# A change to a kernel

A Trainium2 kernel in raw Bass. Each change is traced through the code before it is run; then its result is given, and at the end why.

## The inputs

From the reference program:

~~~python
D_MODEL = 1024
BATCH = 1
SEQ = 256
DEPTH = 4
N_MIXERS = 3
N_MEM = 256
GRID_W = 64
HEAD_DIM = 64
ROPE_THETA = 10000.0
LN_EPS = 1e-5
RMS_EPS = 1e-6
MASK_VALUE = -1e30
FNET_GROUPS = 4
GQA_Q_HEADS = D_MODEL // HEAD_DIM
GQA_KV_HEADS = GQA_Q_HEADS // 4
Q_BLOCK = 128
DIL_PAIRS = ((128, 1), (512, 4), (2048, 16))
DIL_GROUPS = len(DIL_PAIRS)
DIL_HEADS = D_MODEL // HEAD_DIM
DIL_WIDTH = DIL_GROUPS * DIL_HEADS * HEAD_DIM
MEM_HEADS = 4
MEM_WIDTH = MEM_HEADS * HEAD_DIM
BRANCH_WIDTH = D_MODEL
INNER = BRANCH_WIDTH + MEM_WIDTH
TAIL = INNER + MEM_WIDTH
COLS_A = TAIL
COLS_B = GQA_Q_HEADS * HEAD_DIM + 2 * GQA_KV_HEADS * HEAD_DIM + TAIL
COLS_C = 3 * DIL_WIDTH + TAIL
N_LAYERS_A = (DEPTH + 2) // 3
N_LAYERS_B = (DEPTH + 1) // 3
N_LAYERS_C = DEPTH // 3
DEEPNORM_ALPHA = (2.0 * DEPTH) ** 0.25
DEEPNORM_BETA = (8.0 * DEPTH) ** -0.25
DEPTH_2 = 2
CHUNK = 128
D_MIX = D_MODEL
GMLP_HEADS = 4
GMLP_HEAD_DIM = 64
GMLP_W = GMLP_HEADS * GMLP_HEAD_DIM
SSD_HEADS = 6
def setup_inputs(seed=0):
    out = dict(first_inputs(seed))
    for name, value in second_inputs(seed + 1).items():
        if name != "x":
            out[name + "_2"] = value
    return out
def setup_inputs(seed=0):
    import zlib
    import numpy as np
    out = dict(_drawn_inputs(seed))
    spreads = {}
    factors = {'mem': 2.999,
     'w_mem_kv': 2.778,
     'q_norm_g': 8.0,
     'k_norm_g': 8.0,
     'gmlp_v_norm_g_2': 21.351,
     'gmlp_b_s_2': 8.0,
     'ssd_conv_b_2': 2.865,
     'ssd_norm_g_2': 4.023,
     'mla_q_norm_g_2': 8.0,
     'mla_kv_norm_g_2': 8.0,
     'final_norm_g_2': 22.465,
     'norm_mlp_g_2': 2.864}
    for name, (base, spread) in spreads.items():
        noise = np.random.default_rng([zlib.crc32(name.encode()), seed]).standard_normal(out[name].shape)
        drawn = base * np.exp(spread * noise) if base else spread * noise
        out[name] = __import__('jax').numpy.asarray(drawn.astype(out[name].dtype))
    for name, factor in factors.items():
        out[name] = (out[name] * factor).astype(out[name].dtype)
    return out
~~~

## The kernel

This version passes the check below. Parts that the changes do not touch are left out, as marked.

~~~python
from contextlib import ExitStack
import numpy as np
import concourse.bass as bass
from concourse import mybir
F32 = mybir.dt.float32
F32R = mybir.dt.float32r
I32 = mybir.dt.int32
ACT = mybir.ActivationFunctionType
ALU = mybir.AluOpType
AX = mybir.AxisListType
P = 128
S = 256
NB = S // P
D = 1024
KT = D // P
# ... lines 16 to 18 left out
BIG = 3.0e38
# ... lines 20 to 25 left out
PROBS = 4
# ... lines 27 to 75 left out
    pairs = [p for p0, p1, _, _ in MIRRORED for p in range(p0, p1)]
# ... lines 77 to 110 left out
def build(nc, A, out):
    _, n_kept = constants()
    with ExitStack() as ctx:
# ... lines 114 to 118 left out
        h_both = sb("h_both", [P, KT, 2, S], F32R)
        h_hi, h_lo = h_both[:, :, 0, :], h_both[:, :, 1, :]
# ... lines 121 to 138 left out
        split_t = sb("split_t", [P, 2, 512])
# ... lines 140 to 142 left out
        banks_all = ctx.enter_context(nc.psum_tensor("bank", [P, 8, 512], F32))
        bank = [banks_all[:, i, :] for i in range(8)]
# ... lines 145 to 151 left out
        class Steps:
# ... lines 153 to 156 left out
            def at(self, key):
                return self.order.setdefault(key, len(self.order) + 1)
            def after(self, key):
                return self.sem, self.at(key)
            def next(self, key):
                self.made += 1
                assert self.at(key) == self.made, (key, self.at(key), self.made)
                self.unit[key] = len(units) - 1
                return 1
        every = []
        product_done = Steps("product_done")
        act_read = Steps("act_read")
        dve_read = Steps("dve_read")
        tiles_read = Steps("tiles_read")
# ... lines 171 to 186 left out
        h_rounded = Steps("h_rounded")
        h_ready = Steps("h_ready")
# ... lines 189 to 243 left out
        left = {}
# ... lines 245 to 327 left out
        def col(nm, l):
            at, n = col_at[nm]
            return col_b[:, at + l * n:at + (l + 1) * n]
# ... lines 331 to 341 left out
        LAYER_NAMES = [f"{k}{j}" for k, j in LAYERS] + [("d0", "mix")]
# ... lines 343 to 377 left out
        def turn_bank(nxt, b, j):
            return (1, 3, 6, 7)[j] if nxt == "a1" and b == 1 else 4 + j
# ... lines 380 to 391 left out
        def _(pe):
            def unit(source):
                u = len(units)
                units.append(source)
                pe.wait_ge(w_split.sem, w_split.at(u))
                slot, (_, kts, n) = u % SPLIT_SLOTS, source
                return u, [w[:, slot, 0:kts * n].rearrange("p (k n) -> p k n", k=kts) for w in (w_hi, w_lo)]
            def mm3(o, lhs, rhs, start, stop):
                nc.tensor.matmul(o, lhs[0], rhs[0], start=start, stop=False)
                nc.tensor.matmul(o, lhs[0], rhs[1], start=False, stop=False)
                return nc.tensor.matmul(o, lhs[1], rhs[0], start=False, stop=stop)
            def hT(k, b=None):
                cols = slice(0, S) if b is None else slice(b * P, (b + 1) * P)
                return h_hi[:, k, cols], h_lo[:, k, cols]
            def rT(k, b=None):
                cols = slice(0, S) if b is None else slice(b * P, (b + 1) * P)
                return r_hi[:, k, cols], r_lo[:, k, cols]
            def feature_half(key, b, source, half, reader):
                if half == 0:
                    if b in left:
                        pe.wait_ge(*left[b])
                    left[b] = reader.after(key)
                    open_unit[key] = unit(source)
                u, w = open_unit[key]
                for k in range(KT):
                    i = mm3(bank[b][:, half * S:(half + 1) * S], [a[:, k, half * P:(half + 1) * P] for a in w], hT(k), k + half == 0, k + half == KT)
                if half == 1:
                    i.then_inc(product_done.sem, product_done.next(key))
                    unit_done[u] = key
            def feature_major(key, b, source, act, reader=act_read, hidden=None, between=None):
                if b in left:
                    pe.wait_ge(*left[b])
                left[b] = reader.after(key)
                o = bank[b]
                u, w = unit(source)
                _, kts, n = source
                tiles = n // P
                step = kts if hidden is None else 2
                for k0 in range(0, kts, step):
                    if hidden is not None:
                        pe.wait_ge(h_ready.sem, h_ready.at((hidden, k0 // 2)))
                    for m in range(tiles):
                        for k in range(k0, k0 + step):
                            i = mm3(o[:, m * S:(m + 1) * S], [a[:, k, m * P:(m + 1) * P] for a in w], act(k),
                                    k + m == 0, k == kts - 1 and m == tiles - 1)
# ... lines 437 to 440 left out
            def token_major(keys, banks, sources, act, reader=act_read, hidden=None, opened=True, closed=True, between=None, midway=None):
                for b in range(NB):
                    if opened and banks[b] in left:
                        pe.wait_ge(*left[banks[b]])
                    left[banks[b]] = reader.after(keys[b])
                o = [bank[banks[b]] for b in range(NB)]
                k0 = 0
                for s, source in enumerate(sources):
# ... lines 449 to 451 left out
                    for k2, b in [(k2, b) for k2 in range(0, kts, step) for b in range(NB)]:
                        last_unit = s == len(sources) - 1
                        for k in range(k2, k2 + step):
                            if hidden is not None and b == 0 and k % 2 == 0:
                                pe.wait_ge(h_ready.sem, h_ready.at((hidden, (k0 + k) // 2)))
                            i = mm3(o[b][:, 0:n], act(k0 + k, b), [a[:, k, :] for a in w],
# ... lines 458 to 469 left out
            def transposes(key, b, ins, reader, width=P):
                if b in left:
                    pe.wait_ge(*left[b])
                left[b] = reader.after(key)
# ... lines 474 to 477 left out
            def hidden_from_rows(L, b0):
                for b in range(NB):
                    for j in range(4):
                        if b == 0:
# ... lines 482 to 484 left out
                            left[b0 + j] = (tiles_scaled if j % 2 else tiles_read).after((L, "zt", j))
# ... lines 486 to 492 left out
                        if b == NB - 1:
                            i.then_inc(product_done.sem, product_done.next((L, "zt", j)))
            def turn_rows(L, b, js=range(4)):
                for j in js:
# ... lines 497 to 503 left out
                    left[n_b] = (tiles_scaled if b == 0 and j != 1 else tiles_read).after((L, "zt", b, j))
                    for k in (2 * j, 2 * j + 1):
                        i = nc.tensor.transpose(bank[n_b][:, k % 2 * P:(k % 2 + 1) * P], z[:, b, k * P:(k + 1) * P], ident)
                    i.then_inc(product_done.sem, product_done.next((L, "zt", b, j)))
            def turn_last(L, b, js):
                for j in js:
# ... lines 510 to 513 left out
                    if b == 0:
                        if 4 + j in left:
                            pe.wait_ge(*left[4 + j])
                        left[4 + j] = (tiles_scaled if j % 2 else tiles_read).after((L, "zt", j))
# ... lines 518 to 520 left out
                    if b == 1:
                        i.then_inc(product_done.sem, product_done.next((L, "zt", j)))
            def turn_x(L, j):
                pe.wait_ge(*left[4 + j])
                left[4 + j] = act_read.after(("x", j))
# ... lines 526 to 529 left out
            def chunk_by_halves(before, L, keys, banks, sources, reader):
                opened = []
                for b in range(NB):
                    if banks[b] in left:
                        pe.wait_ge(*left[banks[b]])
                    left[banks[b]] = reader.after(keys[b])
                    for kh in range(2):
                        if b == 0:
                            opened.append(unit(sources[kh]))
                        u, (hi, lo) = opened[kh]
                        for k in range(4):
                            if k % 2 == 0:
                                pe.wait_ge(h_ready.sem, h_ready.at((L, b, 2 * kh + k // 2)))
                            m = mm3(bank[banks[b]][:, :], hT(4 * kh + k, b), (hi[:, k, :], lo[:, k, :]), kh + k == 0, kh == 1 and k == 3)
                        if kh == 1:
                            m.then_inc(product_done.sem, product_done.next(keys[b]))
                            unit_done[u] = keys[b]
                        elif b == 1:
                            m.then_inc(product_done.sem, product_done.next(("unit", u)))
                            unit_done[u] = ("unit", u)
                        else:
                            turn_rows(before, 1)
            def stream_tiles(L, added, n):
                for j in (2 * n, 2 * n + 1):
                    if 4 + j in left:
                        pe.wait_ge(*left[4 + j])
                    left[4 + j] = tiles_read.after((L, "zt", j))
                    for b in range(NB):
                        pe.wait_ge(dve_read.sem, dve_read.at((*added, n, b)))
                        for m in range(2):
                            k = 2 * j + m
                            i = nc.tensor.transpose(bank[4 + j][:, m * S + b * P:m * S + (b + 1) * P], x[:, b, k * P:(k + 1) * P], ident)
                    i.then_inc(product_done.sem, product_done.next((L, "zt", j)))
            def residual(L, n, bs=range(NB)):
                for b in bs:
                    if 2 * n + b in left:
                        pe.wait_ge(*left[2 * n + b])
                    if (n, b) == (1, 0):
                        left[2 * n + b] = rows_normal_v.after((L, 0))
                    elif (n, b) == (0, 1) and L == LAYER_NAMES[len(LAYERS) - 1]:
                        left[2 * n + b] = rows_normal_v.after((L, 1))
                    else:
                        left[2 * n + b] = rows_normal.after((L, b, n))
# ... lines 573 to 576 left out
            def out_unit(L, i, n, k0, kts, bs=range(NB), turned=None):
# ... lines 578 to 580 left out
                for b in bs:
                    for k in range(kts):
                        if n == 0 and b == 0 and k % 2 == 0:
                            pe.wait_ge(r_ready.sem, r_ready.at((L, (k0 + k) // 2)))
                        m = mm3(bank[2 * n + b][:, :], rT(k0 + k, b), [a[:, k, :] for a in w], False, k0 + k == 7)
# ... lines 586 to 600 left out
            left[0] = act_read.after(("cols", "a"))
# ... lines 602 to 608 left out
            left[4] = act_read.after(("mem", "k"))
            units.append(rows_of(A["w_mem_kv"], 0, KT, 0, MEM_W))
            first = [w[:, 0, 0:KT * MEM_W].rearrange("p (k n) -> p k n", k=KT) for w in (w_hi, w_lo)]
            for kh in range(2):
# ... lines 613 to 616 left out
                for m in range(2):
                    for k in range(4 * kh, 4 * kh + 4):
                        i = mm3(bank[4][:, m * S:(m + 1) * S], [a[:, k, m * P:(m + 1) * P] for a in first], rT(k), k + m == 0, k == KT - 1 and m == 1)
            i.then_inc(product_done.sem, product_done.next(("mem", "k")))
            unit_done[0] = ("mem", "k")
            u, w = unit(rows_of(A["w_mem_kv"], 0, KT, MEM_W, MEM_W))
            if 5 in left:
                pe.wait_ge(*left[5])
            left[5] = act_read.after(("mem", "v"))
# ... lines 626 to 633 left out
            for li, (kind, j) in enumerate(LAYERS):
# ... lines 635 to 642 left out
                if kind == "a":
                    w = A["w_in_a"][j]
                    def spectrum():
                        if j == 0:
                            pe.wait_ge(consts_loaded, 32)
                            pe.wait_ge(tables_split.sem, tables_split.at("lo"))
                        for g, b in [(g, b) for g in range(4) for b in range(NB)] if j == 0 else [(g, b) for b in range(NB) for g in range(4)]:
# ... lines 650 to 653 left out
                            if j == 1:
                                pe.wait_ge(h_ready.sem, h_ready.at((L, b, g)))
# ... lines 656 to 1058 left out
            for l in range(2):
# ... lines 1060 to 1084 left out
                def row_broadcast():
                    for b in range(NB):
                        pe.wait_ge(row_scales.sem, row_scales.at(((L, "mix"), b)))
# ... lines 1088 to 1252 left out
                     (lambda pair: stream_tiles((L, "mix"), ("d0", "dn"), 1) if pair == 0 else None))
# ... lines 1254 to 1304 left out
                stream_tiles((L, "mlp"), (L, "wo"), 0)
                mix_out(1, 1, (1,))
                def up(e):
                    for u in range(2):
# ... lines 1309 to 1315 left out
                        for k0 in range(0, KT, step):
                            if e + u == 0:
                                pe.wait_ge(h_ready.sem, h_ready.at(((L, "mlp"), k0 // 2)))
                            for m in range(2):
                                o = bank[2 * u + m]
                                for k in range(k0, k0 + step):
                                    hi, lo = [a[:, k, m * P:(m + 1) * P] for a in w]
# ... lines 1323 to 1325 left out
                                stream_tiles((L, "mlp"), (L, "wo"), 1)
# ... lines 1327 to 1344 left out
        def _(sp):
            def load_unit(u):
# ... lines 1347 to 1350 left out
                else:
                    for part in range(2):
                        sp.dma_start(dst[:, :, part * n // 2:(part + 1) * n // 2], source[:, :, part, :]).then_inc(w_loaded[u % RAW_SLOTS], 16)
# ... lines 1354 to 1408 left out
        def _(act):
            def round_unit(u):
# ... lines 1411 to 1414 left out
                nc.scalar.activation(w_hi[:, u % SPLIT_SLOTS, 0:kts * n], w_raw[:, u % RAW_SLOTS, 0:kts * n], ACT.Copy).then_inc(w_rounded.sem, w_rounded.next(u))
            def round_weights(key, ahead=SPLIT_SLOTS):
                for u in range(w_rounded.made, min(N_UNITS, product_done.unit[key] + 1 + ahead)):
                    round_unit(u)
            def evac(key, dst, src, func=ACT.Copy, scale=1.0, bias=0.0, ahead=SPLIT_SLOTS):
                round_weights(key, ahead)
                act.wait_ge(product_done.sem, product_done.at(key))
                args = {} if func == ACT.Copy else {"bias": bias}
                nc.scalar.activation(dst, src, func, scale=scale, **args).then_inc(act_read.sem, act_read.next(key))
            def flat2(a):
                return a.rearrange("p a b -> p (a b)")
            def hidden_hi(L, nxt, tiles, tiles_there):
                for j in range(4):
                    act.wait_ge(tiles_there.sem, tiles_there.at((L, "zt", j)))
                    nc.scalar.activation(h_hi[:, 2 * j:2 * j + 2, :], tiles[:, j % 2, :].rearrange("p (m s) -> p m s", m=2), ACT.Copy)\
                        .then_inc(h_rounded.sem, h_rounded.next((nxt, j)))
            def half_hi(nxt, b, j, there):
                act.wait_ge(there.sem, there.made if there is tiles_scaled else there.at((L, "zt", b, j)))
                nc.scalar.activation(h_hi[:, 2 * j:2 * j + 2, b * P:(b + 1) * P], kept_pair(nxt, j)[:, :, b * P:(b + 1) * P], ACT.Copy).then_inc(h_rounded.sem, h_rounded.next((nxt, b, j)))
            def normal_rows(L, b, n):
                act.wait_ge(row_stats.sem, row_stats.at((L, b)))
                nc.scalar.activation(z[:, b, n * 512:(n + 1) * 512], bank[2 * n + b][:, :], ACT.Identity,
                                     scale=S_(8 + b, 1), bias=S_(10 + b, 1)).then_inc(rows_normal.sem, rows_normal.next((L, b, n)))
            def spectrum(L, j, g):
                round_weights((L, "f1", g, 0), 1)
                act.wait_ge(product_done.sem, product_done.at((L, "f1", g, 0)))
                o = bank[f1_bank(j, g, 0)][:, 0:2 * HALF].rearrange("p (s k) -> p s k", s=2)
                nc.scalar.activation(spectra[:, 0, g, 0, :, :], o[:, :, 0:P], ACT.Copy)
                nc.scalar.activation(spectra[:, 0, g, 1, :, :], o[:, :, P:0:-1], ACT.Copy).then_inc(spectrum_read.sem, spectrum_read.next((L, "f1", g, 0)))
            def hidden_halves_hi(L, nxt, gain, shift):
                fourier = nxt[0] == "a"
                normal_rows(L, 0, 0)
                for j in (0, 2, 3):
# ... lines 1448 to 1450 left out
                    act.wait_ge(product_done.sem, product_done.at((L, "zt", 0, j)))
                    for m in range(2):
                        k = 2 * j + m
                        ins = nc.scalar.activation(kept_pair(nxt, j)[:, m, 0:P], bank[4 + j][:, m * P:(m + 1) * P], ACT.Identity,
                                                   scale=gain[:, k:k + 1], bias=shift[:, k:k + 1])
                    ins.then_inc(tiles_scaled.sem, tiles_scaled.next((L, "zt", 0, j)))
                    half_hi(nxt, 0, j, tiles_scaled)
                    if j == 0:
                        half_hi(nxt, 0, 1, tiles_read)
                        round_weights((L, "zt", 1, 0), 1)
# ... lines 1461 to 1463 left out
                for j in range(4):
                    if fourier:
                        for g in ((0, 1), (2,), (3,), ())[j]:
                            spectrum(nxt, 1, g)
                    half_hi(nxt, 1, j, tiles_read)
            for j in range(4):
                act.wait_ge(product_done.sem, product_done.at(("mem", "t", j)))
                nc.scalar.activation(flat2(r_hi[:, 2 * j:2 * j + 2, :]), bank[4 + j][:, :], ACT.Copy).then_inc(split_hi.sem, split_hi.next(("mem", j)))
            act.wait_ge(w_loaded[0], 16)
            nc.scalar.activation(w_hi[:, 0, 0:UNIT // 2], w_raw[:, 0, 0:UNIT // 2], ACT.Copy).then_inc(first_rounded.sem, first_rounded.next(0))
            nc.scalar.activation(w_hi[:, 0, UNIT // 2:], w_raw[:, 0, UNIT // 2:], ACT.Copy).then_inc(w_rounded.sem, w_rounded.next(0))
            evac(("cols", "a"), col_a[:], bank[0][:, 0:N_COL_A], ahead=0)
            round_unit(1)
            for b, n in BY_SCALAR:
# ... lines 1478 to 1481 left out
                nc.scalar.activation(z[:, b, n * 512:(n + 1) * 512], x_in[:, b, n * 512:(n + 1) * 512], ACT.Identity,
                                     scale=S_(8 + b, 1), bias=S_(10 + b, 1)).then_inc(rows_normal.sem, rows_normal.next(("in", b, n)))
            evac(("mem", "k"), flat2(mkT[:, :, :]), bank[4][:, :], ahead=0)
            gain, shift = ln_cols(0)
            for j, what in ((1, "scaled"), (0, "hi"), (1, "hi"), (3, "scaled"), (2, "hi"), (3, "hi")):
                if what == "scaled":
                    act.wait_ge(product_done.sem, product_done.at(("in", "zt", j)))
                    for m in range(2):
                        k, half = 2 * j + m, slice(m * S, (m + 1) * S)
                        ins = nc.scalar.activation(kept_pair("a0", j)[:, m, :].rearrange("p (a b c) -> p a b c", a=4, b=4), bank[j][:, half].rearrange("p (c b a) -> p a b c", a=4, b=4), ACT.Identity, scale=gain[:, k:k + 1], bias=shift[:, k:k + 1])
                    ins.then_inc(tiles_scaled.sem, tiles_scaled.next(("in", "zt", j)))
                else:
                    there = tiles_scaled if j % 2 else tiles_read
                    act.wait_ge(there.sem, there.at(("in", "zt", j)))
                    nc.scalar.activation(h_hi[:, 2 * j:2 * j + 2, :], kept_pair("a0", j), ACT.Copy).then_inc(h_rounded.sem, h_rounded.next(("a0", j)))
# ... lines 1497 to 1501 left out
            nc.scalar.activation(ident_r[:], ident, ACT.Copy).then_inc(tables_rounded.sem, tables_rounded.next(0))
            round_weights(("a0", "qm"), 1)
            for li, (kind, j) in enumerate(LAYERS):
# ... lines 1505 to 1507 left out
                if kind == "a":
# ... lines 1509 to 1523 left out
                    def sines(t):
# ... lines 1525 to 1529 left out
                        nc.scalar.activation(sine_sums(t), sums[:, :, N_COS:S], ACT.Copy).then_inc(sines_read.sem, sines_read.next((L, "f2", t)))
# ... lines 1531 to 1621 left out
                else:
# ... lines 1623 to 1683 left out
                    def v_section(vh, turned, before):
                        for i in range(6):
                            heads("v", vh, i, turned=(turned, 2) if i == before else None)
                            if i % 2:
                                if (vh, i) == (1, 1):
                                    act.wait_ge(product_done.sem, product_done.at((L, "ao", 1)))
                                for b in range(NB):
# ... lines 1691 to 1693 left out
                                    nc.scalar.activation(cv[:, b, i // 2, :], bank[C_BANK["v", vh, i // 2, b]][:, :], ACT.Copy).then_inc(values_read.sem, values_read.next(key))
# ... lines 1695 to 1698 left out
                    for n, u in enumerate(C_EARLY_GATES):
                        heads("gates", n, turned=(1, 2) if n == 1 else None)
                        if u == "qm":
                            round_weights((L, "qm"), 1)
                            act.wait_ge(product_done.sem, product_done.at((L, "qm")))
                            nc.scalar.activation(flat2(c_qmT), bank[C_BANK["gates", n, 0]][:, :], ACT.Copy, scale=0.125).then_inc(gate_read.sem, gate_read.next((L, "qm")))
# ... lines 1705 to 1729 left out
                else:
# ... lines 1731 to 1733 left out
                    gain, shift = ln_cols(li + 1)
                    def tile_scaled(j):
                        act.wait_ge(product_done.sem, product_done.at((L, "zt", j)))
                        for m in range(2):
                            k, half = 2 * j + m, slice(m * S, (m + 1) * S)
                            ins = nc.scalar.activation(tile_place(j)[:, half].rearrange("p (c b a) -> p a b c", a=4, b=4), bank[4 + j][:, half].rearrange("p (a b c) -> p a b c", a=4, b=4),
                                                       ACT.Identity, scale=gain[:, k:k + 1], bias=shift[:, k:k + 1])
                        ins.then_inc(tiles_scaled.sem, tiles_scaled.next((L, "zt", j)))
                    def tile_hi(j):
                        there = tiles_scaled if j % 2 else tiles_read
                        act.wait_ge(there.sem, there.at((L, "zt", j)))
                        for m in range(2):
                            ins = nc.scalar.activation(h_hi[:, 2 * j + m, :], tile_place(j)[:, m * S:(m + 1) * S], ACT.Copy, scale=col("mix", 0)[:, 2 * j + m:2 * j + m + 1])
                        ins.then_inc(h_rounded.sem, h_rounded.next((LAYER_NAMES[li + 1], j)))
                    tile_scaled(1)
                    tile_hi(0)
                    tile_hi(1)
                    tile_scaled(3)
# ... lines 1752 to 1758 left out
            def half_squares(L, key, b, n):
                cols = slice(n * 512, (n + 1) * 512)
                row_squares(z[:, b, cols], x[:, b, cols], S_(2 * b + n, 1), (L, key, b, n))
            for l in range(2):
                L = f"d{l}"
                if l == 0:
                    for j in range(4):
                        evac(("x", j), x[:, :, j * S:(j + 1) * S], bank[4 + j][:, :].rearrange("p (b n) -> p b n", b=NB), ahead=2)
                        if j % 2:
                            act.wait_ge(act_read.sem, act_read.at(("x", j)))
                            for b in range(NB):
                                half_squares(L, "mix", b, j // 2)
                    round_weights((L, "cq", 0), 2)
                    act.wait_ge(rows_b_loaded, 16 * ROW_B_DMAS)
                    nc.scalar.activation(row[:, 652:664], row[:, 652:664], ACT.Exp).then_inc(a_exp.sem, a_exp.next(0))
                else:
                    round_weights(("d0", "dn", 1, 0), SPLIT_SLOTS - 1)
                    hidden_hi((L, "mix"), (L, "mix"), split_t, tiles_read)
                    round_weights(("d0", "dn", 1, 1))
                    for n in range(2):
                        for b in range(NB):
                            act.wait_ge(dve_read.sem, dve_read.at(("d0", "dn", n, b)))
                            half_squares(L, "mix", b, n)
                def half_chunk_read(nm, b, dst, src, func, scale=1.0, ahead=None):
                    evac((L, nm, b), dst, src, func, scale=scale, ahead=2 + b if ahead is None else ahead)
                def head_tiles(p):
                    evac((L, "qt", p), flat2(mqT[0:M_QK, 2 * p:2 * p + 2, :]), bank[QT_BANK[p]][0:M_QK, :], scale=float(M_QK) ** -0.5, ahead=2)
                    evac((L, "kt", p), flat2(mkvT[0:M_QK, 2 * p:2 * p + 2, :]), bank[KT_BANK[p]][0:M_QK, :], ahead=2)
                def pair_exp(p):
                    for h in (2 * p, 2 * p + 1):
# ... lines 1789 to 1791 left out
                        for b, (c0, c1) in enumerate(((0, P), (P, P + S))):
# ... lines 1793 to 1796 left out
                            nc.scalar.activation(prob[:, h % PROBS, c0:c1], masked[:, h % 2, c0:c1], ACT.Exp, scale=-1.0,
# ... lines 1798 to 1803 left out
                gains = [col("cq", l)[:, k:k + 1] for k in range(3)] + [col("ckv", l)[:, k:k + 1] for k in range(2)]
                def latents_hi(t):
                    act.wait_ge(product_done.sem, product_done.at((L, "lt", t)))
                    for m in range(1 if t == 1 else 2):
                        k = (0, 2, 3)[t] + m
                        ins = nc.scalar.activation(r_hi[:, 5 + k, :], bank[LATENT_BANK[t]][:, m * S:(m + 1) * S], ACT.Identity, scale=gains[k])
                    ins.then_inc(split_hi.sem, split_hi.next((L, "lt", t)))
                def latent_squares(nm, a, c0, n, s0):
                    for b in range(NB):
                        act.wait_ge(act_read.sem, act_read.at((L, nm, b)))
                        row_squares(split_t[:, 1, 0:n], a[:, b, c0:c0 + n], S_(44 + s0 + b, 1), (L, nm, b))
                for b in range(NB):
                    act.wait_ge(row_scales.sem, row_scales.at(((L, "mix"), b)))
                    half_chunk_read("cq", b, cqt[:, b, :], bank[CQ_BANK[b]][:, 0:DTQ], ACT.Identity, S_(8 + b, 1))
# ... lines 1818 to 1820 left out
                for b in range(NB):
                    half_chunk_read("ck", b, ckt[:, b, :], bank[CK_BANK[b]][:, 0:KVR], ACT.Identity, S_(8 + b, 1))
# ... lines 1823 to 1831 left out
                for n in range(2):
                    for b in range(NB):
# ... lines 1834 to 1836 left out
                        nc.scalar.activation(ktok[:, b, n * 288:(n + 1) * 288].rearrange("p (h d) -> p h d", h=3)[:, :, 0:DH], o[:, :, 0:DH], ACT.Copy)
                        nc.scalar.activation(kvtok[:, b, n * 384:(n + 1) * 384].rearrange("p (h d) -> p h d", h=3)[:, :, DH:P], o[:, :, DH:P], ACT.Copy).then_inc(act_read.sem, act_read.next(key))
# ... lines 1839 to 1842 left out
                nc.scalar.activation(b_tok, bank[XS_BANK[0]][:, SSD_W:512], ACT.Copy)
                nc.scalar.activation(xs[:, 0, :], bank[XS_BANK[0]][:, 0:SSD_W], ACT.Copy).then_inc(act_read.sem, act_read.next((L, "xs", 0)))
# ... lines 1845 to 1857 left out
                for g in range(4):
                    row_squares(split_t[:, 1, 0:192], flat2(y_b)[:, 192 * g:192 * g + 192], S_(496 + g, 1), (L, "y", g))
                for b in range(NB):
                    half_chunk_read("uv", b, uv[:, b, :], bank[UV_BANK[b]][:, :], ACT.Gelu_apprx_tanh, S_(8 + b, 1), 2)
                    act.wait_ge(act_read.sem, act_read.at((L, "uv", b)))
                    row_squares(split_t[:, 1, 0:256], uv[:, b, 256:512], S_(48 + b, 1), (L, "uv", b))
                head_tiles(1)
                act.wait_ge(product_done.sem, product_done.at((L, "bt", 0)))
                for m in range(2):
                    ins = nc.scalar.activation(r_hi[:, 2 + m, :], bank[MIXER_BANK[0]][:, m * S:(m + 1) * S], ACT.Identity, scale=col("ssd", l)[:, m:m + 1])
                ins.then_inc(split_hi.sem, split_hi.next((L, "bt", 0)))
                act.wait_ge(product_done.sem, product_done.at((L, "bt", 1)))
                nc.scalar.activation(r_hi[:, 4, :], bank[MIXER_BANK[1]][:, 0:S], ACT.Identity, scale=col("ssd", l)[:, 2:3]).then_inc(split_hi.sem, split_hi.next((L, "bt", 1)))
                head_tiles(2)
                pair_exp(0)
                act.wait_ge(product_done.sem, product_done.at((L, "at")))
                nc.scalar.activation(flat2(r_hi[:, 0:2, :]), bank[GATING_BANK][:, :], ACT.Copy).then_inc(split_hi.sem, split_hi.next((L, "at")))
# ... lines 1875 to 1877 left out
                pair_turned(1)
                round_weights((L, "uv", 1))
                act.wait_ge(product_done.sem, product_done.at((L, "co", 0)))
                nc.scalar.activation(flat2(r_hi[:, 5:7, :]), bank[HEAD_BANK[0]][:, :], ACT.Copy).then_inc(split_hi.sem, split_hi.next((L, "co", 0)))
                pair_turned(2)
                round_weights((L, "t", 3))
                act.wait_ge(product_done.sem, product_done.at((L, "co", 1)))
                nc.scalar.activation(r_hi[:, 7, :], bank[HEAD_BANK[1]][:, 0:S], ACT.Copy).then_inc(split_hi.sem, split_hi.next((L, "co", 1)))
                round_weights((L, "co", 1))
                round_weights((L, "wo", 1, 0), SPLIT_SLOTS - 1)
                hidden_hi((L, "mlp"), (L, "mlp"), split_t, tiles_read)
                round_weights((L, "wo", 1, 1))
                for e in range(8):
                    if 1 <= e <= NB:
                        for n in range(2):
                            act.wait_ge(dve_read.sem, dve_read.at((L, "wo", n, e - 1)))
                            half_squares(L, "mlp", e - 1, n)
                    for u in range(2):
                        key = (L, "up", e, u)
                        round_weights(key)
                        act.wait_ge(product_done.sem, product_done.at(key))
# ... lines 1899 to 1901 left out
                        nc.scalar.activation(low, up_sums(e, u, 1), ACT.Copy).then_inc(up_low.sem, up_low.next(key))
# ... lines 1903 to 1906 left out
                        nc.scalar.activation(flat2(r_hi[:, t0:t0 + 2, :]), split_t[:, u, :], ACT.Copy).then_inc(square_hi.sem, square_hi.next(key))
# ... lines 1908 to 1915 left out
            nc.scalar.activation(z[:, 1, 0:512], z[:, 1, 0:512], ACT.Copy, scale=S_(9, 1)).then_inc(half_out.sem, half_out.next(1))
        @block.vector
        def _(dve):
# ... lines 1919 to 1938 left out
            MUL, ADD, SUB = ALU.mult, ALU.add, ALU.subtract
# ... lines 1940 to 1948 left out
            def split(hi, lo, value):
                link(v.tensor_copy(hi, value))
                return v.tensor_tensor(lo, value, hi.bitcast(F32), SUB)
            def first_tiles():
                gain, shift = ln_cols(0)
                for j in (0, 2):
                    product(("in", "zt", j), 1)
                    for m in range(2):
                        k, half = 2 * j + m, slice(m * S, (m + 1) * S)
                        ins = v.tensor_scalar(kept_pair("a0", j)[:, m, :].rearrange("p (a b c) -> p a b c", a=4, b=4), bank[j][:, half].rearrange("p (c b a) -> p a b c", a=4, b=4), gain[:, k:k + 1], shift[:, k:k + 1], MUL, ADD)
                    ins.then_inc(tiles_read.sem, tiles_read.next(("in", "zt", j)))
                for j in range(4):
                    pair = slice(2 * j, 2 * j + 2)
                    there = tiles_scaled if j % 2 else tiles_read
                    dve.wait_ge(there.sem, there.at(("in", "zt", j)))
                    dve.wait_ge(h_rounded.sem, h_rounded.at(("a0", j)))
                    v.tensor_tensor(h_lo[:, pair, :], kept_pair("a0", j), h_hi[:, pair, :].bitcast(F32), SUB).then_inc(h_ready.sem, h_ready.next(("a0", j)))
                dve.wait_ge(h_ready.sem, h_ready.made)
            def hidden_halves(L, nxt, gain, shift):
                def half_lo(b, j):
                    pair, cols = slice(2 * j, 2 * j + 2), slice(b * P, (b + 1) * P)
                    dve.wait_ge(h_rounded.sem, h_rounded.at((nxt, b, j)))
                    v.tensor_tensor(h_lo[:, pair, cols], kept_pair(nxt, j)[:, :, cols], h_hi[:, pair, cols].bitcast(F32), SUB).then_inc(h_ready.sem, h_ready.next((nxt, b, j)))
                def scaled(b, j):
# ... lines 1973 to 1976 left out
                    ins.then_inc(tiles_read.sem, tiles_read.next((L, "zt", b, j)))
# ... lines 1978 to 1981 left out
                v.tensor_scalar(z[:, 0, 512:], bank[2][:, :], S_(152, 1), S_(8, 1), SUB, MUL).then_inc(rows_normal_v.sem, rows_normal_v.next((L, 0)))
# ... lines 1983 to 1994 left out
                for j in range(5):
                    if j < 4:
                        scaled(1, j)
                    if j:
                        dve.wait_ge(tiles_read.sem, tiles_read.at((L, "zt", 1, j - 1)))
                        half_lo(1, j - 1)
                dve.wait_ge(h_ready.sem, h_ready.made)
# ... lines 2002 to 2017 left out
            def normal_half(L, src):
                v.tensor_scalar(z[:, 1, 0:512], src, S_(154, 1), S_(9, 1), SUB, MUL).then_inc(rows_normal_v.sem, rows_normal_v.next(L))
            def gated(L, j, key, src, parts=range(3), ahead=SPLIT_SLOTS - 1):
                t, pair = split_t[:, 0, :], slice(2 * j, 2 * j + 2)
                for part in parts:
                    if part == 0:
                        product(key, ahead)
                        v.scalar_tensor_tensor(t, src, 1.0 / ALPHA, flat2(gate[:, pair, :]), MUL, MUL).then_inc(out_read.sem, out_read.next(key))
                    elif part == 1:
                        dve.wait_ge(out_read.sem, out_read.at(key))
                        v.tensor_copy(flat2(r_hi[:, pair, :]), t).then_inc(gated_hi.sem, gated_hi.next((L, j)))
                    else:
                        dve.wait_ge(gated_hi.sem, gated_hi.at((L, j)))
                        v.tensor_tensor(flat2(r_lo[:, pair, :]), t, flat2(r_hi[:, pair, :]).bitcast(F32), SUB).then_inc(r_ready.sem, r_ready.next((L, j)))
                        dve.wait_ge(r_ready.sem, r_ready.made)
            def gated_tokens(L, j, key, src):
                t = split_t[:, 0, :]
                both, sums = [a.rearrange("p (c s) -> p c s", c=2) for a in (t, src)]
                pair = slice(2 * j, 2 * j + 2)
# ... lines 2037 to 2073 left out
            v.tensor_tensor(w_lo[:, 0, 0:UNIT // 2], w_raw[:, 0, 0:UNIT // 2], w_hi[:, 0, 0:UNIT // 2].bitcast(F32), SUB).then_inc(first_split.sem, first_split.next(0))
            dve.wait_ge(w_rounded.sem, w_rounded.at(0))
            v.tensor_tensor(w_lo[:, 0, UNIT // 2:], w_raw[:, 0, UNIT // 2:], w_hi[:, 0, UNIT // 2:].bitcast(F32), SUB).then_inc(w_split.sem, w_split.next(0))
# ... lines 2077 to 2090 left out
            v.tensor_tensor(flat2(dft_lo[:, :, :]), const_once, flat2(dft_hi[:, :, :]).bitcast(F32), SUB).then_inc(tables_split.sem, tables_split.next("lo"))
            for li, (kind, j) in enumerate(LAYERS):
# ... lines 2093 to 2124 left out
                elif kind == "b":
# ... lines 2126 to 2148 left out
                    def rope_q(half, b):
                        s3, rb = rope(b, half * 512, 8, 0, b_sq[:, b, :], 8 + 16 * half + 8 * b)
                        v.tensor_tensor(s3, s3, rb, MUL).then_inc(roped.sem, roped.next((L, "q", half, b)))
# ... lines 2152 to 2309 left out
                else:
# ... lines 2311 to 2314 left out
                    v.tensor_scalar(z[:, 0, 512:], bank[2][:, :], S_(152, 1), S_(8, 1), SUB, MUL).then_inc(rows_normal_v.sem, rows_normal_v.next((L, 0)))
# ... lines 2316 to 2319 left out
                    v.tensor_scalar(z[:, 1, 0:512], bank[1][:, :], S_(154, 1), S_(9, 1), SUB, MUL).then_inc(rows_normal_v.sem, rows_normal_v.next((L, 1)))
                    dve.wait_ge(act_read.sem, act_read.at(("cols", "b")))
                    gain, shift = ln_cols(li + 1)
                    for j in (0, 2):
                        product((L, "zt", j), 1)
                        for m in range(2):
                            k, half = 2 * j + m, slice(m * S, (m + 1) * S)
                            ins = v.tensor_scalar(tile_place(j)[:, half].rearrange("p (c b a) -> p a b c", a=4, b=4), bank[4 + j][:, half].rearrange("p (a b c) -> p a b c", a=4, b=4),
                                                  gain[:, k:k + 1], shift[:, k:k + 1], MUL, ADD)
                        ins.then_inc(tiles_read.sem, tiles_read.next((L, "zt", j)))
                    for j in range(4):
                        dve.wait_ge(h_rounded.sem, h_rounded.at((LAYER_NAMES[li + 1], j)))
                        for m in range(2):
                            k = 2 * j + m
                            ins = v.scalar_tensor_tensor(h_lo[:, k, :], tile_place(j)[:, m * S:(m + 1) * S], col("mix", 0)[:, k:k + 1], h_hi[:, k, :].bitcast(F32), MUL, SUB)
                        ins.then_inc(h_ready.sem, h_ready.next((LAYER_NAMES[li + 1], j)))
# ... lines 2336 to 2349 left out
            for l in range(2):
# ... lines 2351 to 2366 left out
                def softplus():
# ... lines 2368 to 2379 left out
                    v.tensor_tensor(S_(64, 12).rearrange("p (b h) -> p b h", b=NB), dt.rearrange("p (b h) -> p b h", b=NB), a_neg[:, l, :].unsqueeze(1).to_broadcast([P, NB, SSD_H]), MUL).then_inc(steps_ready.sem, steps_ready.next((L, "dtA")))
# ... lines 2381 to 2392 left out
                def scale_channels(u, n):
                    product((L, "xbc", u), 1)
                    dve.wait_ge(act_read.sem, act_read.at((L, "rms")))
                    v.tensor_tensor(xbcT[:, 2 * u:2 * u + n, 3:3 + S], bank[XBC_BANK[u]][:, 0:n * S].rearrange("p (t s) -> p t s", t=n),
                                    masked[:, 0, 0:S].unsqueeze(1).to_broadcast([P, n, S]), MUL).then_inc(xbc_scaled.sem, xbc_scaled.next((L, "xbc", u)))
# ... lines 2398 to 2423 left out
                def cumulated():
# ... lines 2425 to 2428 left out
                    v.tensor_tensor(S_(124, 6), cum[:, 12:18], cum[:, 0:6], SUB).then_inc(steps_in.sem, steps_in.next((L, "end")))
# ... lines 2430 to 2462 left out
                def chunk_inputs():
# ... lines 2464 to 2466 left out
                    v.tensor_tensor(x_dec.rearrange("p (h d) -> p h d", h=SSD_H), xs[:, 0, :].rearrange("p (h d) -> p h d", h=SSD_H), S_(490, 6).unsqueeze(2).to_broadcast([P, SSD_H, DH]), MUL).then_inc(state_in.sem, state_in.next(L))
# ... lines 2468 to 2483 left out
                def spatial_weights():
                    product((L, "wst"), 1)
                    v.tensor_tensor(wsT, bank[WST_BANK][:, :].rearrange("p (h t) -> p h t", h=4), K("upto").unsqueeze(1).to_broadcast([P, 4, P]), MUL).then_inc(dve_read.sem, dve_read.next((L, "wst")))
                yf = flat2(y_b)
                def state_rows():
# ... lines 2489 to 2494 left out
                    for g in range(2):
                        v.tensor_tensor(t3[:, 192 * g:192 * g + 192].rearrange("p (h d) -> p h d", h=3),
                                        bank[YO_BANK][:, 192 * g:192 * g + 192].rearrange("p (h d) -> p h d", h=3),
                                        S_(142 + 3 * g, 3).unsqueeze(2).to_broadcast([P, 3, DH]), MUL).then_inc(state_read.sem, state_read.next((L, "yo", g)))
# ... lines 2499 to 2519 left out
                def mixer_norm():
# ... lines 2521 to 2524 left out
                    v.tensor_tensor(y4, y4, S_(500, 4).unsqueeze(2).to_broadcast([P, 4, 192]), MUL).then_inc(mixer_out.sem, mixer_out.next((L, "b")))
                def split_lo(key, dst, src, hi, flow, gain=None):
                    dve.wait_ge(split_hi.sem, split_hi.at(key))
                    if gain is None:
                        v.tensor_tensor(dst, src, hi.bitcast(F32), SUB).then_inc(flow.sem, flow.next(key))
# ... lines 2530 to 2534 left out
                def pair_max(p):
                    for h in (2 * p, 2 * p + 1):
                        product((L, "s", h), 0)
                        o = bank[MLA_SCORE_BANK[h]]
                        for b, (c0, c1) in enumerate(((0, P), (P, P + S))):
# ... lines 2540 to 2543 left out
                            ins = v.tensor_tensor_reduce(out=masked[:, h % 2, c0:c1], in0=o[:, c0:c1], in1=K("causal")[:, c0:c1] if b == 0 else K("causal")[:, P:P + S],
                                                      scale=-1.0, scalar=BIG, op0=ADD, op1=ALU.min, accum_out=S_(16 + 4 * (h % PROBS) + b, 1))
# ... lines 2546 to 2559 left out
                for b in range(NB):
                    rms(L, "mix", b).then_inc(row_scales.sem, row_scales.next(((L, "mix"), b)))
# ... lines 2562 to 2601 left out
                gains = [col("ssd", l)[:, k:k + 1] for k in range(3)]
# ... lines 2603 to 2607 left out
                split_lo((L, "at"), flat2(r_lo[:, 0:2, :]), bank[GATING_BANK][:, :], flat2(r_hi[:, 0:2, :]), r_ready)
                pair_normal(0)
                pair_max(2)
                pair_normal(1)
                weights((L, "uv", 1), 2)
                pair_normal(2)
                weights((L, "uv", 1), 3)
                split_lo((L, "co", 0), flat2(r_lo[:, 5:7, :]), bank[HEAD_BANK[0]][:, :], flat2(r_hi[:, 5:7, :]), out_read)
                weights((L, "t", 3), 3)
                split_lo((L, "co", 1), r_lo[:, 7, :], bank[HEAD_BANK[1]][:, 0:S], r_hi[:, 7, :], out_read)
                def tile_scaled(part, gain, j):
                    product((part, "zt", j), SPLIT_SLOTS - 1 if j < 2 else 1)
                    if j >= 2:
                        dve.wait_ge(h_ready.sem, h_ready.at((part, j - 2)))
                    for m in range(2):
                        k = 2 * j + m
                        ins = v.tensor_scalar(split_t[:, j % 2, m * S:(m + 1) * S], bank[4 + j][:, m * S:(m + 1) * S], gain[:, k:k + 1], None, MUL)
                    ins.then_inc(tiles_read.sem, tiles_read.next((part, "zt", j)))
                def tile_lo(part, j):
                    pair = slice(2 * j, 2 * j + 2)
                    dve.wait_ge(tiles_read.sem, tiles_read.at((part, "zt", j)))
                    dve.wait_ge(h_rounded.sem, h_rounded.at((part, j)))
                    v.tensor_tensor(h_lo[:, pair, :], split_t[:, j % 2, :].rearrange("p (m s) -> p m s", m=2), h_hi[:, pair, :].bitcast(F32), SUB)\
                        .then_inc(h_ready.sem, h_ready.next((part, j)))
                def rows_and_tiles(part, gain, added, banks, factors):
                    for b in range(NB):
                        add_rows((*added, 0, b), 0, b, bank[banks[b]], factor=factors[b])
                    tile_scaled(part, gain, 0)
                    tile_scaled(part, gain, 1)
                    tile_lo(part, 0)
                    for b in range(NB):
                        add_rows((*added, 1, b), 1, b, bank[banks[2 + b]], factor=factors[b])
                    tile_lo(part, 1)
                    tile_scaled(part, gain, 2)
                    tile_scaled(part, gain, 3)
                    tile_lo(part, 2)
                    tile_lo(part, 3)
                    dve.wait_ge(h_ready.sem, h_ready.made)
                rows_and_tiles((L, "mlp"), col("mlp", l), (L, "wo"), range(4), (None, None))
                for e in range(8):
                    if 3 <= e < 3 + NB:
                        b = e - 3
                        link(rms(L, "mlp", b))
                        tt(S_(10 + b, 1), S_(8 + b, 1), S_(8 + b, 1), MUL)
                    for u in range(2):
                        key = (L, "up", e, u)
                        f = split_t[:, u, :]
# ... lines 2655 to 2664 left out
                        v.tensor_tensor(flat2(r_lo[:, t0:t0 + 2, :]), f, flat2(r_hi[:, t0:t0 + 2, :]).bitcast(F32), SUB).then_inc(r_ready.sem, r_ready.next(key))
                        dve.wait_ge(r_ready.sem, r_ready.made)
                if l == 0:
                    rows_and_tiles(("d1", "mix"), col("mix", 1), (L, "dn"), range(4, 8), [S_(10 + b, 1) for b in range(NB)])
                for n in range(2 if l == 1 else 0):
# ... lines 2670 to 2673 left out
                    for b in range(NB):
                        add_rows((L, "dn", n, b), n, b, bank[4 + 2 * n + b], factor=S_(10 + b, 1))
                        if n == 1:
                            cols = slice(512 * b, D)
# ... lines 2678 to 2680 left out
        for steps in every:
# ... lines 2682 to 2698 left out
~~~

## The check

Each version is built for the chip and then run in the instruction-level simulator with its race detector on. The run must end, and the outputs must be finite and agree with the reference within bounds. A version can fail by a data race, a semaphore race, a deadlock, NaN or inf, wrong values, a read of memory that it has not written, or a refusal by the build. The simulator fills memory that was never written with NaN and refuses most reads of bytes that still belong to an earlier tile.

## Change 1, to the kernel above

~~~diff
--- before.py
+++ after.py
@@ -400,6 +400,10 @@
                 nc.tensor.matmul(o, lhs[0], rhs[0], start=start, stop=False)
                 nc.tensor.matmul(o, lhs[0], rhs[1], start=False, stop=False)
                 return nc.tensor.matmul(o, lhs[1], rhs[0], start=False, stop=stop)
+            def mm2(o, lhs, k, start, stop):
+                hi, lo = lhs
+                nc.tensor.matmul(o, lo, h_hi[:, k, :], start=start, stop=False)
+                return nc.tensor.matmul(o.unsqueeze(1).to_broadcast([P, 2, S]), hi, h_both[:, k, :, :], start=False, stop=stop)
             def hT(k, b=None):
                 cols = slice(0, S) if b is None else slice(b * P, (b + 1) * P)
                 return h_hi[:, k, cols], h_lo[:, k, cols]
@@ -414,7 +418,7 @@
                     open_unit[key] = unit(source)
                 u, w = open_unit[key]
                 for k in range(KT):
-                    i = mm3(bank[b][:, half * S:(half + 1) * S], [a[:, k, half * P:(half + 1) * P] for a in w], hT(k), k + half == 0, k + half == KT)
+                    i = mm2(bank[b][:, half * S:(half + 1) * S], [a[:, k, half * P:(half + 1) * P] for a in w], k, k + half == 0, k + half == KT)
                 if half == 1:
                     i.then_inc(product_done.sem, product_done.next(key))
                     unit_done[u] = key
~~~

### Trace

1. Hunk one adds `mm2(o, lhs, k, start, stop)` on the PE queue. It issues a matmul of `lo` by `h_hi[:, k, :]` into `o`. A second matmul of `hi` by `h_both[:, k, :, :]` goes into `o.unsqueeze(1).to_broadcast([P, 2, S])`. Hunk two makes `feature_half` call `mm2` instead of `mm3(..., hT(k), ...)`. It touches `bank[b]`, `w_hi`, `w_lo`, `h_both` and, through the returned instruction, `product_done`.

2. Operand names first. `u, w = open_unit[key]` holds what `unit` returns, built by `for w in (w_hi, w_lo)`, so the caller's list is [hi tile, lo tile]. `hi, lo = lhs` unpacks it in that order. The old three terms were hi·h_hi, hi·h_lo and lo·h_hi. The new terms are lo·h_hi, then hi·[h_hi | h_lo]. It is the same set in another order, and lo·lo is absent from both. A changed fp32 summation order moves only rounding.

3. Shapes: `h_both` is [P, KT, 2, S], so `h_both[:, k, :, :]` is [128, 2, 256], 512 contiguous F32R elements per partition. The first 256 are `h_hi[:, k, :]` and the next 256 are `h_lo[:, k, :]`, by `h_hi, h_lo = h_both[:, :, 0, :], h_both[:, :, 1, :]`. The stationary slice is 128 columns. The Trainium skill's TensorE page allows a moving operand of 128×512 for all dtypes, so 512 is exactly at the limit. Moving and output both have free shape [2, 256].

4. The output is dim 0 = 128 partitions, then [step 0, count 2], then [step 1, count 256]. Does it leave the bank? For half 0 it addresses columns 0..255, for half 1 columns 256..511, each 1 KiB inside one 2 KiB bank. Partitions come only from dim 0. Each fp32 column is named twice, 256 columns apart in the stream. `unsqueeze(1).to_broadcast` is already called on access patterns here, as in `a_neg[:, l, :].unsqueeze(1).to_broadcast(...)`, though the printed uses are inputs, not outputs.

5. Do two visits to one column by one matmul add both values? Run k = 0, half = 0. The first matmul has `start=True`: it clears the bits of the whole bank and overwrites columns 0..255 with lo·h_hi, setting their bits. The second has `start=False`. Column c is met first with hi·h_hi; the bit is set, so it adds. At stream position 256 + c it is met with hi·h_lo; the bit is still set, so it adds again. The skill's PSUM page describes a matmul without the first flag as adding or overwriting element by element according to the bit, which gives the intended sum. It states no exception for an output naming an element twice. The duplicate-destination warning on the DMA page concerns DMA writes, whereas this is the PE's accumulate path.

6. Would the order of the two matmuls matter? Had the broadcast one carried `start=True`, the overwrite behavior could have lost the first pass. It never does: `start` goes only to the lo matmul, and `stop` only to the broadcast one.

7. Middle trip, k = 4, half = 0: start = (4 == 0) is false; both matmuls accumulate. Half 1, k = 0: k + half = 1, so no start. Columns 256..511 had their bits cleared by the bank-wide clear at half 0. The lo matmul therefore overwrites there and sets the bits, then the broadcast adds twice. Last trip, k = 7, half = 1: k + half = 8 = KT, stop true.

8. Semaphores: `i` is the return of the broadcast matmul, the last instruction issued for the key. `i.then_inc(product_done.sem, product_done.next(key))` stays one increment under half 1. PE matmuls complete in program order, so this still covers both. No wait was removed, and the `left[b]` guard still precedes the first write.

9. Does any new read come early? For each k the old code read `h_hi` and `h_lo` at all S columns; the new code reads the same bytes. The old group's second matmul already needed `h_lo`; the new first one needs only `h_hi`. The callers are in left-out lines, but the bytes wanted before the first instruction pair finishes are unchanged.

10. Left open: the printed material does not say how the builder or simulator treats a zero-step PSUM output. A scatter that keeps only the last visit would drop hi·h_hi, giving wrong values; a builder check would refuse the operand. No printed line shows either. By the stated per-element rule, the sum is complete. The riskiest access is the doubled write to `o`, closed by `start=start` on the lo matmul, which sets the bits beforehand. The forecast is a pass, with wrong values as the main alternative.

Verdict before the run: it passes the check (chance of passing: 62 in 100).

### Result

The version was refused by the build.

~~~text
AssertionError: Matmult output 0 (bank): the access pattern [[4096, 128], [0, 2], [1, 256]] ([step, count] pairs, steps in elements) names some elements more than once. No semaphore wait can go between two writes of one instruction, and bass does not define which of them stays (an accumulating DMA loses additions). Name each element once, or split the instruction into several, each waiting for the one before to complete.
  line 835, in _: gate(4, 1)
  line 824, in gate: feature_half((L, "gate", u), b, rows_of(w, 0, KT, 1536 + u * 256, 256), half, gate_read)
  line 421, in feature_half: i = mm2(bank[b][:, half * S:(half + 1) * S], [a[:, k, half * P:(half + 1) * P] for a in w], k, k + half == 0, k + half == KT)
  line 406, in mm2: return nc.tensor.matmul(o.unsqueeze(1).to_broadcast([P, 2, S]), hi, h_both[:, k, :, :], start=False, stop=stop)
~~~

## Why change 1 failed

Another version passed the same check. Against the failing version (the hunks that bear on the fault; 5 others are left out):

~~~diff
--- before.py
+++ after.py
@@ -400,10 +400,6 @@
                 nc.tensor.matmul(o, lhs[0], rhs[0], start=start, stop=False)
                 nc.tensor.matmul(o, lhs[0], rhs[1], start=False, stop=False)
                 return nc.tensor.matmul(o, lhs[1], rhs[0], start=False, stop=stop)
-            def mm2(o, lhs, k, start, stop):
-                hi, lo = lhs
-                nc.tensor.matmul(o, lo, h_hi[:, k, :], start=start, stop=False)
-                return nc.tensor.matmul(o.unsqueeze(1).to_broadcast([P, 2, S]), hi, h_both[:, k, :, :], start=False, stop=stop)
             def hT(k, b=None):
                 cols = slice(0, S) if b is None else slice(b * P, (b + 1) * P)
                 return h_hi[:, k, cols], h_lo[:, k, cols]
@@ -418,7 +414,7 @@
                     open_unit[key] = unit(source)
                 u, w = open_unit[key]
                 for k in range(KT):
-                    i = mm2(bank[b][:, half * S:(half + 1) * S], [a[:, k, half * P:(half + 1) * P] for a in w], k, k + half == 0, k + half == KT)
+                    i = mm3(bank[b][:, half * S:(half + 1) * S], [a[:, k, half * P:(half + 1) * P] for a in w], hT(k), k + half == 0, k + half == KT)
                 if half == 1:
                     i.then_inc(product_done.sem, product_done.next(key))
                     unit_done[u] = key
~~~

The build stops at the second matmul of `mm2`: `nc.tensor.matmul(o.unsqueeze(1).to_broadcast([P, 2, S]), hi, h_both[:, k, :, :], start=False, stop=stop)`. `o` is `bank[b][:, half * S:(half + 1) * S]`, 128 partitions by 256 fp32 columns. `banks_all` is [P, 8, 512], so one partition row is 8 × 512 = 4096 elements. Inserting a broadcast dimension of 2 gives the pattern that the message prints, `[[4096, 128], [0, 2], [1, 256]]`. The step of 0 with a count of 2 addresses each of the 256 columns twice within one instruction.

The deciding rule comes from the message: an output may not name an element more than once, because bass does not define which of the two writes stays. It is applied when the matmul is built, before the written bits or any semaphore matter, and the message names no flag that lifts it. The message's call chain goes from `gate(4, 1)` through `feature_half` to `mm2`.

The passing version removes `mm2` and calls `mm3(..., hT(k), ...)` again. There hi·h_hi and hi·h_lo are two matmuls, each naming the 256 columns once, and the second accumulates onto the first. That cures the cause: no output repeats an element.

On a chip. The build refuses this version, so no program exists and nothing reaches a chip.

The trace in hindsight. Step 4 reached the right operand. It wrote the output as "[step 0, count 2], then [step 1, count 256]" and noted that the printed broadcasts "are inputs, not outputs". It even counted that "Each fp32 column is named twice", but checked only bank bounds and partitions and did not ask whether an output may do so, though a repeat is harmless in a source and is a double write in a destination.

Step 5 took the PSUM page's element-by-element rule as covering two visits inside one instruction. That page describes what a matmul does at an element according to its bit; it does not promise this for an output naming the element twice. The same step dismissed the DMA page's advice, "Name each element once", as DMA-only. That page indeed speaks of DMA, so it does not decide the case, but it marked the hazard.

Step 10 named the refusal and still ranked wrong values as the main alternative, closing with `start=start`, which cannot affect a rule on the access pattern. The zero step was visible in `to_broadcast([P, 2, S])` before the build. Steps 2, 3 and 8 hold on recount, and so do the start and stop flags of step 7; its "then the broadcast adds twice" repeats the unsupported reading of step 5.

To carry over. When a change folds two accumulating matmuls into one by broadcasting the output, write out the output's [step, count] pairs: by the build's message, a step of 0 with a count above 1 in a matmul output is refused, and the message makes no exception for accumulation.
